# A change to a kernel

A Trainium2 kernel in raw Bass. Each change is traced through the code before it is run; then its result is given, and at the end why.

## The inputs

From the reference program:

~~~python
D_MODEL = 1024
BATCH = 1
SEQ = 1024
DEPTH = 1
CHUNK = 64
N_META = 16
HEAD_DIM = 64
SB_HEADS = 8
SWA_HEADS = 8
SWA_KV_HEADS = 2
SWA_GROUP = SWA_HEADS // SWA_KV_HEADS
SB_WIDTH = SB_HEADS * HEAD_DIM
SWA_WIDTH = SWA_HEADS * HEAD_DIM
SWA_KV_WIDTH = SWA_KV_HEADS * HEAD_DIM
MIX_WIDTH = SB_WIDTH + SWA_WIDTH
IN_WIDTH = 3 * SB_WIDTH + SWA_WIDTH + 2 * SWA_KV_WIDTH
IN_SPLITS = (SB_WIDTH, 2 * SB_WIDTH, 3 * SB_WIDTH, 3 * SB_WIDTH + SWA_WIDTH,
             3 * SB_WIDTH + SWA_WIDTH + SWA_KV_WIDTH)
SB_BLOCK = 128
WINDOW = 128
WINDOW_CHUNKS = WINDOW // CHUNK
ROPE_THETA = 10000.0
PEER_HEADS = 8
PEER_N_KEYS = 128
PEER_N_EXPERTS = PEER_N_KEYS * PEER_N_KEYS
PEER_KEY_DIM = 128
PEER_HALF = PEER_KEY_DIM // 2
PEER_TOPK = 16
PEER_TOKEN_BLOCK = 128
RMS_EPS = 1e-6
kernel_name = 'hybrid_stickbreak_swa_sink_peer_block'
_drawn_inputs = setup_inputs
def setup_inputs(seed: int = 0) -> dict:
    key = jax.random.key(seed)
    ks = jax.random.split(key, 16)
    f32 = jnp.float32
    nrm = lambda k, shape, s: jax.random.normal(k, shape, f32) * s
    return {
        'x': nrm(ks[0], (BATCH, SEQ, D_MODEL), 1.0),
        'meta_tokens': nrm(ks[1], (N_META, D_MODEL), 1.0),
        'ln_mix': 1.0 + nrm(ks[2], (DEPTH, D_MODEL), 0.02),
        'w_in': nrm(ks[3], (DEPTH, D_MODEL, IN_WIDTH), D_MODEL ** -0.5),
        'sb_out_norm': 1.0 + nrm(ks[4], (DEPTH, SB_WIDTH), 0.02),
        'swa_out_norm': 1.0 + nrm(ks[5], (DEPTH, SWA_WIDTH), 0.02),
        'sinks': nrm(ks[6], (DEPTH, SWA_HEADS), 0.5),
        'w_out': nrm(ks[7], (DEPTH, MIX_WIDTH, D_MODEL), MIX_WIDTH ** -0.5),
        'ln_ffn': 1.0 + nrm(ks[8], (DEPTH, D_MODEL), 0.02),
        'peer_query': nrm(ks[9], (DEPTH, D_MODEL, PEER_HEADS * PEER_KEY_DIM), D_MODEL ** -0.5),
        'peer_sub_keys': nrm(ks[10], (DEPTH, PEER_HEADS, 2, PEER_N_KEYS, PEER_HALF), PEER_HALF ** -0.5),
        'expert_u': nrm(ks[11], (DEPTH, PEER_N_EXPERTS, D_MODEL), D_MODEL ** -0.5),
        'expert_v': nrm(ks[12], (DEPTH, PEER_N_EXPERTS, D_MODEL), 0.1),
        'final_norm': 1.0 + nrm(ks[13], (D_MODEL,), 0.02),
    }
def setup_inputs(seed=0):
    import zlib
    import numpy as np
    out = dict(_drawn_inputs(seed))
    spreads = {}
    factors = {'sb_out_norm': 17.387,
     'swa_out_norm': 16.875,
     'sinks': 8.0,
     'ln_ffn': 30.244,
     'final_norm': 7.559}
    for name, (base, spread) in spreads.items():
        noise = np.random.default_rng([zlib.crc32(name.encode()), seed]).standard_normal(out[name].shape)
        drawn = base * np.exp(spread * noise) if base else spread * noise
        out[name] = __import__('jax').numpy.asarray(drawn.astype(out[name].dtype))
    for name, factor in factors.items():
        out[name] = (out[name] * factor).astype(out[name].dtype)
    return out
~~~

## The kernel

This version passes the check below. Parts that the changes do not touch are left out, as marked.

~~~python
from contextlib import ExitStack
import numpy as np
import concourse.bass as bass
from concourse import mybir
F32 = mybir.dt.float32
U32 = mybir.dt.uint32
ALU = mybir.AluOpType
ACT = mybir.ActivationFunctionType
AX = mybir.AxisListType
P = 128
D = 1024
SEQ = 1024
META = 16
HD = 64
HEADS = 8
PAIRS = HEADS // 2
DC = D // P
NT = SEQ // P
L = SEQ + META
QKW = 3 * P
VW = HEADS * HD + P
# ... lines 22 to 27 left out
NKEYS = 128
NEXP = NKEYS * NKEYS
TOPK = 16
PH = 8
K = PH * TOPK
NEG = -1e30
NB = 9
GRP = 2
NG = K // GRP
HALF = P // GRP
SEGS = []
_at = 0
for _a0, _na in ((0, 1), (1, 1), (2, 1), (3, 1), (4, 1), (5, 3), (8, 8)):
    _nb = TOPK // (_a0 + 1)
# ... lines 42 to 47 stand in the diff
def extent(g, j):
    return (P if j < NT else META), (P if j == 2 * g + 1 else 0), (P if 2 * g <= j < NT else 0)
FIRST_UNITS = [(p, j) for c in (0, 2) for j in (1, 0, NT) for p in (c, c + 1)]
FIRST_AT = 11
LATE = {0: (1, group_units(1, 4)), 1: (2, group_units(2, 2)), 3: (3, group_units(3, 2))}
LATE_OF = (0, 1, 1, 3, 3)
LATE_STEP = {0: (3, 2), 1: (2, 1), 3: (3, 2)}
LATE_AT = {f: [28 + LATE_STEP[f][0] * u // LATE_STEP[f][1] for u in range(len(units))]
           for f, (g, units) in LATE.items()}
LOGS, SOFT, LATER = 2, 4, 4
# ... lines 58 to 68 left out
def out_base(b, first):
    return since(0, lambda f: LATE[f][1][-1][0] + 1, b, first)
# ... lines 71 to 77 left out
QA, KA, QB, VA, KV = range(5)
UNIT_KINDS = [(m, p) for p in range(PAIRS) for m in (QA, KA, VA)] + [(KV, 0), (KV, 1)] + [(QB, p) for p in range(PAIRS)]
FRONT_KINDS = [(QB, p) for p in range(PAIRS)] + [(KV, 0)] + [(m, p) for p in range(PAIRS) for m in (QA, KA)]
CHUNKS = ([(m, p, 0, 1) for m, p in FRONT_KINDS] + [(m, p, 1, 2) for m, p in UNIT_KINDS]
          + [(m, p, 2, 4) for m, p in UNIT_KINDS])
NF = len(FRONT_KINDS)
# ... lines 84 to 90 stand in the diff
K_PIECE = {p: i for i, (m, p, tb, c) in enumerate(PIECES) if m == KA and tb == 0}
CHUNK_END = {c: i for i, (m, p, tb, c) in enumerate(PIECES)}
CHUNK_START = {c: i for i, (m, p, tb, c) in reversed(list(enumerate(PIECES)))}
# ... lines 94 to 110 stand in the diff
    return sum(len(parts) for parts in PARTS[:t]) + i + 1
ONE_MORE, NARROW, WIDE = 42, 56, STREAM_BLOCKS * NG
RING = [8, 7, 0, 4, 5, 6, 2, 3]
SLOT, BEFORE, _free = [], [], list(RING)
# ... lines 115 to 123 left out
    BEFORE.append(max((at for at in range(max(0, _G - NB), _G) if SLOT[at] == SLOT[_G]), default=None))
# ... lines 125 to 127 left out
C_IOTA = 6 * P
# ... lines 129 to 133 left out
class Own:
    def __init__(self, engine, semaphore):
        self.engine, self.semaphore, self.n = engine, semaphore, 0
    def link(self, instruction):
        self.n += 1
        instruction.then_inc(self.semaphore, 1)
        self.engine.wait_ge(self.semaphore, self.n)
# ... lines 141 to 145 left out
def block_program(nc, x, meta, w_chunks, w_v, consts, rope_cs, w_out, sinks, ln_ffn, fnorm,
                  w_query, keys_t, experts, out):
    with ExitStack() as ctx:
        def sb(name, words):
            return ctx.enter_context(nc.sbuf_tensor(name, [P, words], F32))
        def sem(name):
            return ctx.enter_context(nc.semaphore(name))
        def scratch(name, shape):
            return nc.dram_tensor(name, shape, F32, kind="Internal").ap()
        def parts(region, sizes):
            at, views = 0, []
# ... lines 157 to 162 left out
        ps = ctx.enter_context(nc.psum_tensor("ps", [P, 8, 512], F32))
# ... lines 164 to 170 left out
        iota = cst[:, C_IOTA:C_IOTA + NC]
# ... lines 172 to 184 left out
        xn0, vall = grid(xn0_v, DC), grid(vall_v, 3)
# ... lines 186 to 213 left out
        pT = pT_v.rearrange("p (a h n) -> p a h n", a=2, h=8)
        s_all = grid(pT_v, 2 * PH)
        ssb = grid(ssb_v[:, 0:HEADS * WIN], HEADS)
        sq = grid(sq_v, 8)
        hnT = grid(sq_v, DC)
        half = TOPK // 2 * NC
        eq_pT, eq_ssb = (
            grid(view[:, 0:2 * step], 2)[:, :, 0:half].rearrange("p u (k n) -> p u k n", n=NC)
            for view, step in ((pT_v, PH * NKEYS), (ssb_v, half)))
        qT = grid(qT_v, PH)
        ob = grid(qT_v[:, 0:512], 4)
        qb_v, vown, oa_v = parts(in_v, [512, P, 512])
        qb = grid(qb_v, 4)
        oa = grid(oa_v, 4)
        topv, topf = grid(topv_v, 16), grid(topf_v, 16)
        topi = grid(topf_v.bitcast(U32), 16)
        cs, ci = grid(cs_v, PH), grid(ci_v, PH)
        tops, posf = grid(tops_v, PH), grid(posf_v, PH)
        pos = grid(posf_v.bitcast(U32), PH)
# ... lines 233 to 261 left out
        r2 = small[:, 44:46]
# ... lines 263 to 278 left out
        consts_in, side_in, wv_in = sem("consts_in"), sem("side_in"), sem("wv_in")
        fnb_in, gain_in = sem("fnb_in"), sem("gain_in")
        xs_out, xs_in = sem("xs_out"), sem("xs_in")
        x_in = [sem(f"x_in{i}") for i in range(NT + 1)]
        squared, scaled, turned, xT_ready = sem("squared"), sem("scaled"), sem("turned"), sem("xT_ready")
        v_summed, v_kept, zeroed = sem("v_summed"), sem("v_kept"), sem("zeroed")
        side_out, v_out, kf_out = sem("side_out"), sem("v_out"), sem("kf_out")
        chunk_in = [sem(f"chunk_in{i}") for i in range(NF + 2)]
        stage_out = [sem(f"stage_out{i}") for i in range(STB)]
        proj_summed, proj_kept, turn_done, rope_done = (
            sem("proj_summed"), sem("proj_kept"), sem("turn_done"), sem("rope_done"))
# ... lines 290 to 296 stand in the diff
            sem("lz_half"), sem("lz_ready"), sem("llog_ready"), sem("lsp_ready"), sem("ltri_done"),
            sem("lacc_ready"), sem("lw_ready"), sem("lw_used"))
        lo_ready, lo_out = sem("lo_ready"), [sem(f"lo_out{i}") for i in range(2)]
        wout_in, wq_in = sem("wout_in"), sem("wq_in")
        wout_scaled = sem("wout_scaled")
        tile_in, score_done, max_ready, exp_ready, p_ready = (
            sem("tile_in"), sem("score_done"), sem("max_ready"), sem("exp_ready"), sem("p_ready"))
        pt_done, pt_kept_a, pt_kept_v, ob_done, ob_ready, ssq_done, r2_ready = (
            sem("pt_done"), sem("pt_kept_a"), sem("pt_kept_v"), sem("ob_done"), sem("ob_ready"),
            sem("ssq_done"), sem("r2_ready"))
        mix_done, h2_ready, h2_squared, hn_ready = (
            sem("mix_done"), sem("h2_ready"), sem("h2_squared"), sem("hn_ready"))
        hnT_done, hnT_kept, qT_done, qT_kept, key_done, key_kept = (
            sem("hnT_done"), sem("hnT_kept"), sem("qT_done"), sem("qT_kept"), sem("key_done"),
            sem("key_kept"))
        oa_in, gate_in, gate_exp, routed = sem("oa_in"), sem("gate_in"), sem("gate_exp"), sem("routed")
        rows_in = [sem(f"rows_in{i}") for i in range(NB)]
        idx_ready, dotted, diag_ready, rows_used = (
            sem("idx_ready"), sem("dotted"), sem("diag_ready"), sem("rows_used"))
        hs_in = sem("hs_in")
        gid_ready = sem("gid_ready")
        h2_copied, h2_free, h3_ready, h3_squared, out_ready, out_done = (
            sem("h2_copied"), sem("h2_free"), sem("h3_ready"), sem("h3_squared"), sem("out_ready"),
            sem("out_done"))
        passed = {}
        for name in ("pe", "act", "dve", "pool", "sp"):
            passed[name] = sem("passed_" + name)
        act_own, dve_own = sem("act_own"), sem("dve_own")
        def gate(eng, name, semaphore, value):
            eng.wait_ge(semaphore, value)
            eng.sem_inc(passed[name], 1)
# ... lines 328 to 330 left out
        def _(sp_eng):
# ... lines 332 to 446 left out
            def late_moves(b, first):
                g, units = LATE[first]
                ub, ob_ = unit_base(b, first), out_base(b, first)
                pairs = units[-1][0] + 1
# ... lines 451 to 465 left out
                at = NG * b + (11 if b else 16)
                for u, (i, j) in enumerate(units):
                    m = u % LKB
                    if u >= 2:
                        piece_moves(at, NG * b + load_group(first, u))
                        at = NG * b + load_group(first, u)
# ... lines 472 to 482 left out
                    else:
                        e.dma_start(grid(lkv[m][:, 0:META], 1), lkm_dram[:, pair_of(i), :]).then_inc(lkv_in[m], 16)
# ... lines 485 to 495 left out
                if b == STREAM_BLOCKS - 1:
                    stored(NP)
                    e.dma_start(fnb[:, :], fnorm.partition_broadcast(P)).then_inc(fnb_in, 16)
                gate(e, "sp", lw_used, ub + len(units))
                load_window(b + 2)
# ... lines 501 to 508 stand in the diff
                e.dma_start(out[P * b:P * b + P, :], h2cur[:, :]).then_inc(out_done, 16)
            for b in range(NT):
                if 0 < b < STREAM_BLOCKS:
                    e.wait_ge(h3_ready, b + 1)
# ... lines 513 to 518 stand in the diff
                    e.sem_inc(h2_free, 1)
                else:
                    piece_moves(0, 12)
# ... lines 522 to 531 left out
            for h in range(2):
                e.wait_ge(out_ready, NT + h)
                cols = slice(D // 2 * h, D // 2 * h + D // 2)
                e.dma_start(out[P * (NT - 1):P * NT, cols], h2cur[:, cols]).then_inc(out_done, 16)
            e.wait_ge(out_done, 16 * NT + 16)
        @block.gpsimd
        def _(pool):
            g = nc.gpsimd
            g.memset(vprev[:, :], 0.0).then_inc(zeroed, 1)
            g.memset(kbcur[:, META:META + CHUNK], 0.0).then_inc(zeroed, 1)
# ... lines 542 to 565 left out
            def add_group(b, late, u):
                at = NG * b + LATE_AT[late][u] + LATER + 4
# ... lines 568 to 595 left out
        def _(act):
            a = nc.scalar
            own = Own(act, act_own)
            link = own.link
# ... lines 600 to 611 left out
            def square_rows(k):
# ... lines 613 to 615 left out
                link(a.activation(pT_v[0:rows, D * (k % 2):D * (k % 2) + D], xt_of[n][0:rows, :], ACT.Square,
                                  accum_out=nssq[0:rows, k:k + 1]))
                rsqrt_of(nr[0:rows, k:k + 1], nssq[0:rows, k:k + 1], D).then_inc(squared, 1)
            def keep_values(k):
                n, rows = ((0, P), (1, P), (2, META))[k]
# ... lines 621 to 627 stand in the diff
                else:
                    a.activation(vall[0:rows, n, 0:512], ps[0:rows, 7, :], ACT.Copy)
                    own_values = (vown[:, :], vall[:, 1, 512:VW])[k]
                    a.activation(own_values, ps[0:rows, 6, 0:P], ACT.Copy).then_inc(v_kept, 1)
            for k in range(5):
                square_rows(k)
            def keep_piece(i):
# ... lines 635 to 637 left out
                sums = piece_sums(i, w)
                if tb == 0 and m in (QA, KA):
                    into = (q_first if m == QA else k_first)[:, p, :]
                elif tb == 0 and m == KV:
                    into = kb_first
                else:
                    s = STAGED.index(i)
                    into = stage[s % STB]
# ... lines 646 to 648 left out
                if m == QB and tb == 0:
                    a.activation(qb[:, p, :], sums[:, 0:P], ACT.Copy, scale=scale)
                    into, sums = into[:, 0:P], sums[:, P:GW]
# ... lines 652 to 654 left out
                a.activation(into, sums, ACT.Copy, scale=scale).then_inc(proj_kept, 1)
# ... lines 656 to 690 left out
            def tile_step(step, t):
# ... lines 692 to 703 left out
                elif step == "ob":
                    act.wait_ge(ob_done, t + 1)
                    a.activation(sq[:, 4:8, :], grid(ps[:, 6, :], 4), ACT.Square)
                    a.activation(ob[:, :, :], grid(ps[:, 6, :], 4), ACT.Copy).then_inc(ob_kept, 1)
                elif step == "oa":
# ... lines 709 to 712 left out
                    a.activation(sq[:, 0:4, :], oa[:, :, :], ACT.Square).then_inc(ob_ready, 1)
# ... lines 714 to 719 left out
                elif step == "ob_r2":
                    act.wait_ge(ob_summed, 1)
                    rsqrt_of(r2[:, 1:2], ps[:, 1, 0:1], HEADS * HD).then_inc(ob_scaled, 1)
                elif step == "r2":
                    act.wait_ge(ssq_done, t + 1)
                    if t:
                        rsqrt_mean(r2, ps[:, 7, 0:2], HEADS * HD).then_inc(r2_ready, 1)
                    else:
                        rsqrt_of(r2[:, 0:1], ps[:, 7, 0:1], HEADS * HD).then_inc(r2_ready, 1)
                elif step == "hnT":
                    for i in range(2):
                        act.wait_ge(hnT_done, 2 * t + i + 1)
                        a.activation(hnT[:, 4 * i:4 * i + 4, :], grid(ps[:, 2 + i, :], 4), ACT.Copy
                                     ).then_inc(hnT_kept, 1)
                elif step == "q0":
# ... lines 735 to 741 stand in the diff
                    i = step[1]
                    act.wait_ge(qT_done, PH * t + 4 * i + 4)
                    h = 1 if t == 0 and i == 0 else 0
                    a.activation(qT[:, 4 * i + h:4 * i + 4, :], grid(ps[:, 4 + i, :], 4)[:, h:4, :], ACT.Copy
                                 ).then_inc(qT_kept, 1)
                elif step[0] == "keys":
                    for m, (i, bank) in enumerate(KEY_PARTS[step[1]]):
                        act.wait_ge(key_done, 4 * t + 2 * step[1] + m + 1)
                        h = 1 if t == 0 and step[1] == 0 else 0
                        a.activation(s_all[:, 4 * i + h:4 * i + 4, :], grid(ps[:, bank, :], 4)[:, h:4, :], ACT.Copy
                                     ).then_inc(key_kept, 1)
                elif step[0] == "gexp":
# ... lines 754 to 760 stand in the diff
                    keep_piece(PIECE_AT[s - 1])
                if s + 5 < len(TILES):
                    square_rows(s + 5)
# ... lines 764 to 778 left out
                    tile_step(("qT", 0), 0)
                    tile_step(("keys", 0), 0)
                if s == 24:
                    tile_step(("qT", 1), 0)
                    tile_step(("keys", 1), 0)
                if FIRST_AT <= s < FIRST_AT + DC:
                    c = (4, 5, 6, 7, 0, 1, 2, 3)[s - FIRST_AT]
                    if s == FIRST_AT:
                        act.wait_ge(wout_in, 16 * DC)
                    last = a.activation(wout[:, c, :], wout[:, c, :], ACT.Copy, scale=mixgain[:, c:c + 1])
                    if c in (7, 1, 3):
# ... lines 790 to 798 stand in the diff
                act.wait_ge(h3_ready, b + 2)
                link(a.activation(qT_v[:, :], h2cur[:, :], ACT.Square, accum_out=r4[:, 0:1]))
                if b < NT - 1:
                    log_exp_table()
                rsqrt_of(r4[:, 1:2], r4[:, 0:1], D).then_inc(h3_squared, 1)
            def experts_of(b, more, late=None):
                for n in range(NG):
                    act.wait_ge(dotted, K * b + GRP * (n + 1))
                    link(a.activation(actv[:, GRP * n:GRP * n + GRP], actv[:, GRP * n:GRP * n + GRP], ACT.Gelu))
                    act.wait_ge(gid_ready, NG * b + n + 1)
# ... lines 809 to 830 left out
        def _(dve):
            v = nc.vector
            own = Own(dve, dve_own)
            link = own.link
# ... lines 835 to 853 left out
            def keep_turned(k):
                n = TILES[k]
                rows = P if n < NT else META
                if n < 2 or n == NT:
                    at = P * n if n < NT else GW
                    into = xn0[:, :, at:at + rows]
                else:
                    into = xnT[:, n // 2 - 1, :, P * (n % 2):P * (n % 2) + P]
# ... lines 862 to 897 left out
            def late_softplus(b, first, u):
                g, units = LATE[first]
                r, c0, own_ = extent(g, units[u][1])
                sp = lsp3[u % 3][0:r, :, :]
                dve.wait_ge(llog_ready, unit_base(b, first) + u + 1)
                softplus(u, sp, sp[:, :, c0:GW], bank(u, r, c0), c0, own_)
            def late_out(b, first, i):
                if i >= 2:
                    dve.wait_ge(lo_out[i % 2], 8 * (out_base(b, first) + i - i % 2))
# ... lines 907 to 920 left out
            def top8(values, places, scores, rows):
                for row in rows:
                    last = v.max(values[:, row, 0:8], scores[:, row, :])
                link(last)
                for row in rows:
                    last = v.max_index(places[:, row, 0:8], values[:, row, 0:8], scores[:, row, :])
                link(last)
            def next8(values, places, scores, rows):
                for row in rows:
                    last = v.match_replace(scores[:, row, :], values[:, row, 0:8], scores[:, row, :], -3e38)
                link(last)
                for row in rows:
                    last = v.max(values[:, row, 8:16], scores[:, row, :])
                link(last)
                for row in rows:
                    last = v.max_index(places[:, row, 8:16], values[:, row, 8:16], scores[:, row, :])
                link(last)
# ... lines 938 to 951 stand in the diff
                if step == "rope":
                    k0 = META if t else 0
                    dve.wait_ge(tile_in, 16 + 80 * t)
# ... lines 955 to 964 left out
                elif step == "mask":
                    dve.wait_ge(score_done, t + 1)
                    if t >= 2 and t - 2 < len(LATE_OF):
                        first = LATE_OF[t - 2]
                        stored = out_base(t - 2, first) + LATE[first][1][-1][0] + 1
                        dve.wait_ge(lo_out[0], 8 * stored)
                        dve.wait_ge(lo_out[1], 8 * stored)
# ... lines 972 to 979 left out
                    v.tensor_scalar(nmx, mx, -1.0, None, ALU.mult).then_inc(max_ready, 1)
# ... lines 981 to 991 left out
                elif step == "ob_add":
# ... lines 993 to 997 left out
                    for i, bank in ((0, 6), (1, 0)):
                        v.scalar_tensor_tensor(out=hg[:, i, :], in0=ps[:, bank, :], scalar=r2[:, 1:2], in1=hg[:, i, :],
                                               op0=ALU.mult, op1=ALU.add).then_inc(ob_added, 1)
# ... lines 1001 to 1014 left out
                elif step == "h2":
# ... lines 1016 to 1020 left out
                    v.scalar_tensor_tensor(out=hg, in0=ps[:, 4:6, :], scalar=r2[:, 1:2], in1=hg,
                                           op0=ALU.mult, op1=ALU.add).then_inc(h2_ready, 1)
                elif step == "hn":
                    dve.wait_ge(h2_squared, t + 1)
                    polish(r3[:, 1:2], r3[:, 0:1], D)
                    for cols in (slice(0, D // 2), slice(D // 2, D)) if t == 0 else (slice(0, D),):
                        v.scalar_tensor_tensor(out=hnn[:, cols], in0=hs[:, cols], scalar=r3[:, 1:2], in1=lnb[:, cols],
                                               op0=ALU.mult, op1=ALU.mult).then_inc(hn_ready, 1)
                elif step[0] in ("scores", "numbers"):
                    h0, h1 = PARTS[t][step[1]]
# ... lines 1031 to 1045 stand in the diff
                    v.tensor_tensor(gn3[:, heads, :], tops[:, heads, :],
                                    tops[:, heads, 0:1].to_broadcast([P, h1 - h0, TOPK]), ALU.subtract
                                    ).then_inc(gate_in, 1)
                    if (t, step[1]) == (0, 0):
                        look_up(0, 1, 1, eq_ssb)
                        spread(idx[0], idxf, TOPK // 2, TOPK).then_inc(idx_ready, 1)
                    else:
                        spread(idx[t % 2], idxf, TOPK * h0, TOPK * h1).then_inc(idx_ready, 1)
                elif step[0] == "routed":
                    h0, h1 = PARTS[t][step[1]]
                    heads = slice(h0, h1)
                    dve.wait_ge(gate_exp, part_number(t, step[1]))
                    link(v.tensor_reduce(gsum[:, heads], gn3[:, heads, :], AX.X, ALU.add))
                    link(v.reciprocal(gsum[:, heads], gsum[:, heads]))
                    link(v.tensor_tensor(gn3[:, heads, :], gn3[:, heads, :],
# ... lines 1061 to 1076 stand in the diff
                    h = step[1]
                    look_up(h, 0, 2, eq_pT if (h < PH // 2 if t else h in (2, 3)) else eq_ssb)
                elif step[0] == "pick":
                    tile_step(("best", step[1]), t)
# ... lines 1081 to 1087 stand in the diff
                at_first.update({(30, 31, 33, 34)[h]: ("top", h), 37 + 3 * h: ("best", h), 38 + 3 * h: ("look", h)})
# ... lines 1089 to 1104 stand in the diff
                    dve.wait_ge(lw_used, len(FIRST_UNITS) * c // 8)
                    first_out(c // 2 - 2)
                    first_out(c // 2 - 1)
                if 0 <= c < len(FIRST_UNITS) // 2:
# ... lines 1109 to 1115 stand in the diff
                        dve.wait_ge(proj_summed, NF)
                        dve.wait_ge(hn_ready, 2)
# ... lines 1118 to 1120 left out
            def add_rows(b):
                dve.wait_ge(rows_used, K * b + K + NB)
                hg = h2cur[:, :].rearrange("p (a n) -> p a n", a=2)
                v.tensor_tensor(hg, ps[:, 0:2, :], hg, ALU.add).then_inc(h3_ready, 1)
            def finish(b):
# ... lines 1126 to 1133 left out
                for h in range(2 if b == NT - 1 else 1):
                    cols = slice(D // 2 * h, D // 2 * h + D // 2) if b == NT - 1 else slice(0, D)
                    v.scalar_tensor_tensor(out=h2cur[:, cols], in0=h2cur[:, cols], scalar=r4[:, 1:2], in1=gain[:, cols],
                                           op0=ALU.mult, op1=ALU.mult).then_inc(out_ready, 1)
            def gated_ident(m):
                b, n = m // NG, m % NG
                for i, (h0, h1) in enumerate(PARTS[b]):
                    if n == TOPK // GRP * h0:
                        dve.wait_ge(routed, part_number(b, i))
                if m >= 3:
                    dve.wait_ge(diag_ready, GRP * (m - 2))
                v.tensor_tensor(gid[m % 3][:, :, :], ident64.unsqueeze(1).to_broadcast([P, GRP, HALF]),
                                gates[b % 2][:, GRP * n:GRP * n + GRP].unsqueeze(2).to_broadcast([P, GRP, HALF]),
                                ALU.mult).then_inc(gid_ready, 1)
# ... lines 1148 to 1188 left out
        def _(pe):
            t_ = nc.tensor
# ... lines 1191 to 1205 left out
            def sum_values(k):
                at, rows = ((0, P), (P, P), (GW, META))[k]
                if k == 0:
                    pe.wait_ge(wv_in, 16)
                    pe.wait_ge(rope_done, 1)
                else:
                    pe.wait_ge(v_kept, k)
# ... lines 1213 to 1219 stand in the diff
                        for c in range(DC):
                            last = t_.matmul(ps[0:rows, bank, 0:w], xn0[:, c, at:at + rows], wv[:, c, c0:c0 + w],
                                             start=c == 0, stop=c == DC - 1)
                last.then_inc(v_summed, 1)
            def sum_piece(i):
# ... lines 1225 to 1227 left out
                if i in (0, 4, NF):
                    gate(pe, "pe", xT_ready, {0: 2, 4: 3, NF: 5}[i])
                if i == NF + NU:
                    gate(pe, "pe", xs_in, 16)
                if i == NF + 1:
# ... lines 1233 to 1240 stand in the diff
                    at = STREAM_GROUPS[i - NH]
                    after = STREAM_GROUPS[i - NH - 1] if i > NH else -1
                    if i == NH:
# ... lines 1244 to 1304 left out
            def first_weigh(u):
                p, j = FIRST_UNITS[u]
                r, c0, own = extent(0, j)
# ... lines 1308 to 1315 stand in the diff
                g, units = LATE[first]
                i, j = units[u]
                r, c0, own = extent(g, j)
# ... lines 1319 to 1352 left out
            def tile_step(step, t):
# ... lines 1354 to 1386 left out
                elif step == "pv":
# ... lines 1388 to 1391 left out
                    for h in range(2):
                        cols = slice(HD * h, HD * h + HD)
# ... lines 1394 to 1412 left out
                elif step[0] == "mix":
# ... lines 1414 to 1416 left out
                    into = 2 + i
# ... lines 1418 to 1421 left out
                    if t == 0 and i == 2:
                        pe.wait_ge(ob_kept, 1)
                        into = 6
                    if t == 0 and i == 3:
                        pe.wait_ge(proj_kept, NF + 1)
                        into = 0
# ... lines 1428 to 1441 left out
                elif step[0] == "query":
# ... lines 1443 to 1446 left out
                    into = ps[:, 7, 0:P] if (t, h) == (0, 0) else ps[:, 4 + h // 4, P * (h % 4):P * (h % 4) + P]
# ... lines 1448 to 1454 left out
                elif step == "key0":
                    pe.wait_ge(q0_kept, 1)
                    pe.wait_ge(proj_kept, NF + 3)
# ... lines 1458 to 1460 left out
                    last.then_inc(key0_done, 1)
                elif step[0] == "keys":
                    if 0 < t <= STREAM_BLOCKS and step[1]:
                        gate(pe, "pe", proj_kept, pieces_by(NG * (t - 1) + KEYS_AT))
                    pe.wait_ge(qT_kept, 2 * t + 1 + step[1])
                    for i, bank in KEY_PARTS[step[1]]:
                        rows = slice(HD * (i // 2), HD * (i // 2) + HD)
                        if bank == 7 and t == 0:
                            gate(pe, "pe", key0_kept, 1)
                        for h in range(1 if t == 0 and step[1] == 0 else 0, 4):
# ... lines 1471 to 1477 stand in the diff
                   24: [("query", h) for h in range(5, PH)] + [("keys", 1)]}
            idle_products(11)
            for k in range(2):
# ... lines 1481 to 1505 left out
            at = {1: ["turn"], 3: ["scores"], 7: ["pT"], 9: ["pv"], 10: [("mix", 0)], 11: [("mix", 1)], 12: ["ssq", ("mix", 2)],
# ... lines 1507 to 1509 left out
            at_first = {0: ["turn"], 3: ["scores"], 10: ["pT"], 12: ["pv"], 13: [("mix", 0)], 14: [("mix", 1)], 15: ["ssq", ("mix", 2)],
# ... lines 1511 to 1570 left out
def kernel(x, meta_tokens, ln_mix, w_in, sb_out_norm, swa_out_norm, sinks, w_out, ln_ffn, peer_query,
# ... lines 1572 to 1598 left out
    for name, array in given:
        arrays["in_" + name] = np.ascontiguousarray(array)
        args.append(nc.dram_tensor("in_" + name, array.shape, F32, kind="ExternalInput").ap())
# ... lines 1602 to 1605 left out
~~~

## The check

Each version is built for the chip and then run in the instruction-level simulator with its race detector on. The run must end, and the outputs must be finite and agree with the reference within bounds. A version can fail by a data race, a semaphore race, a deadlock, NaN or inf, wrong values, a read of memory that it has not written, or a refusal by the build. The simulator fills memory that was never written with NaN and refuses most reads of bytes that still belong to an earlier tile.

## Change 1, to the kernel above

~~~diff
--- before.py
+++ after.py
@@ -42,6 +42,10 @@
     SEGS.append((_a0, _na, _nb, _at))
     _at += _na * _nb
 NC = _at
+LEAD, NL = [], 0
+for _a0, _na, _nb in ((0, 1, 8), (1, 1, 4), (2, 1, 2), (3, 1, 2), (4, 4, 1)):
+    LEAD.append((_a0, _na, _nb, NL))
+    NL += _na * _nb
 GW = 2 * P
 def group_units(g, pairs):
     return [(i, j) for i in range(pairs) for j in list(range(2 * g + 1, -1, -1)) + [NT]]
@@ -84,7 +88,7 @@
 NU = len(UNIT_KINDS)
 PIECES = [(m, p, tb, c) for c, (m, p, t0, t1) in enumerate(CHUNKS) for tb in range(t0, t1)]
 NP = len(PIECES)
-NH = NF + 5
+NH = NF + 4
 SPARE = NF + 11
 STB = 4
 STAGED = [i for i, (m, p, tb, c) in enumerate(PIECES) if m == QB or tb]
@@ -94,17 +98,17 @@
 CHUNK_HOME = [c if c < NF else NF + ((c - NF) % 2 if c < SPARE else 1) for c in range(len(CHUNKS))]
 NEXT_CHUNK = {c: next((a for a in range(max(c + 1, NF), len(CHUNKS)) if CHUNK_HOME[a] == CHUNK_HOME[c]), None)
               for c in range(NF, len(CHUNKS))}
-FRONT_AT = list(range(13)) + [14, 17, 20, 25, 26]
+FRONT_AT = list(range(13)) + [14, 17, 20, 25]
 PIECE_AT = dict(zip(FRONT_AT, range(NH)))
 NS = max(PIECE_AT) + 1
-STREAM_GROUPS = ([1, 2, 4, 6, 7, 8, 9, 11, 13, 21, 23, 33, 35] + [NG + n for n in (0, 1, 4, 5, 9, 10, 17, 18, 21, 22, 25, 26, 33, 34, 43, 44, 53, 54)]
-                 + [2 * NG + n for n in (0, 1, 4, 5, 9, 10, 17, 18, 21, 22, 25, 26, 33, 34, 43, 44, 51, 52)])
+STREAM_GROUPS = ([0, 1, 2, 4, 6, 7, 8, 9, 11, 13, 21, 23, 33, 35]
+                 + [NG * b + n for b in (1, 2) for n in (0, 1, 4, 5, 9, 10, 17, 18, 21, 22, 25, 26, 33, 35, 43, 45, 51, 53)])
 STREAM_AT = {n: NH + k for k, n in enumerate(STREAM_GROUPS)}
 STREAM_BLOCKS = 3
 SSQ_AT, KEYS_AT = (15, 12, 12), 29
 def pieces_by(n):
     return NH + sum(at <= n for at in STREAM_GROUPS)
-PIECE_BANK = [i % 2 for i in range(NF)] + [0, 1, 1, 0, 1] + [7] * (NP - NH)
+PIECE_BANK = [i % 2 for i in range(NF)] + [0, 1, 1, 0] + [7] * (NP - NH)
 PIECE_BEFORE = [max((j for j in range(i) if PIECE_BANK[j] == PIECE_BANK[i]), default=None) for i in range(NP)]
 PARTS = [((0, 1), (1, 2), (2, 4), (4, 6), (6, 8))] + [((0, 4), (4, 8))] * (NT - 1)
 def part_number(t, i):
@@ -290,7 +294,7 @@
         oa_first, fo_out = sem("oa_first"), sem("fo_out")
         kb_out, idx_half = sem("kb_out"), sem("idx_half")
         ob_kept, ob_summed, ob_scaled, ob_added = sem("ob_kept"), sem("ob_summed"), sem("ob_scaled"), sem("ob_added")
-        q0_kept, key0_done, key0_kept = sem("q0_kept"), sem("key0_done"), sem("key0_kept")
+        q0_kept, key0_done, key0_kept, key0_read = sem("q0_kept"), sem("key0_done"), sem("key0_kept"), sem("key0_read")
         eps_set = sem("eps_set")
         lq_in, lkv_in = [sem(f"lq_in{i}") for i in range(2)], [sem(f"lkv_in{i}") for i in range(LKB)]
         lz_half, lz_ready, llog_ready, lsp_ready, ltri_done, lacc_ready, lw_ready, lw_used = (
@@ -501,8 +505,10 @@
                 for p in range(pairs):
                     if last_of(first, p) + LKB >= len(units):
                         store_out(p)
-                gate(e, "sp", lo_out[0], 8 * (ob_ + pairs))
-                gate(e, "sp", lo_out[1], 8 * (ob_ + pairs))
+            def late_half(b, first):
+                stored_out = out_base(b, first) + LATE[first][1][-1][0] + 1
+                gate(e, "sp", lo_out[0], 8 * stored_out)
+                gate(e, "sp", lo_out[1], 8 * stored_out)
                 load_first_half(b + 2)
             def store_block(b):
                 e.wait_ge(out_ready, b + 1)
@@ -513,6 +519,8 @@
                     e.dma_start(hnn[:, :], fnorm.partition_broadcast(P)).then_inc(gain_in, 16)
                     piece_moves(NG * b, NG * b + 2)
                 if b:
+                    if b - 1 < len(LATE_OF):
+                        late_half(b - 1, LATE_OF[b - 1])
                     store_block(b - 1)
                     piece_moves(NG * b + 2, NG * b + 6)
                     e.wait_ge(out_done, 16 * b)
@@ -621,7 +629,7 @@
                 act.wait_ge(v_summed, k + 1)
                 if k == 2:
                     far, cut = ps[HALF:HALF + META, 6, :], VW // 2
-                    a.activation(vall[0:META, 2, 0:cut], ps[0:META, 7, 0:cut], ACT.Copy)
+                    a.activation(vall[0:META, 2, 0:cut], ps[0:META, 6, 0:cut], ACT.Copy)
                     a.activation(vall[0:META, 2, cut:512], far[:, 0:512 - cut], ACT.Copy)
                     act.wait_ge(zeroed, 2)
                     a.activation(vprev[0:META, :], far[:, 512 - cut:VW - cut], ACT.Copy).then_inc(v_kept, 1)
@@ -735,7 +743,7 @@
                     act.wait_ge(qT_done, 1)
                     a.activation(qT[:, 0, :], ps[:, 7, 0:P], ACT.Copy).then_inc(q0_kept, 1)
                 elif step == "key0":
-                    act.wait_ge(key0_done, 1)
+                    act.wait_ge(key0_read, 1)
                     a.activation(s_all[:, 0, :], ps[:, 1, 0:P], ACT.Copy)
                     a.activation(s_all[:, PH, :], ps[:, 7, 0:P], ACT.Copy).then_inc(key0_kept, 1)
                 elif step[0] == "qT":
@@ -754,7 +762,7 @@
                     h0, h1 = PARTS[t][step[1]]
                     act.wait_ge(gate_in, part_number(t, step[1]))
                     a.activation(gn[:, TOPK * h0:TOPK * h1], gn[:, TOPK * h0:TOPK * h1], ACT.Exp).then_inc(gate_exp, 1)
-            at0 = {9: ["exp", ("V", 0)], 10: ["pT"], 11: [("V", 1)], 12: [("V", 2)], 14: ["ob"], 16: ["ob_r2"], 19: ["oa", "r2"],
+            at0 = {9: ["exp", ("V", 0)], 10: ["pT"], 11: [("V", 1)], 13: [("V", 2)], 14: ["ob"], 16: ["ob_r2"], 19: ["oa", "r2"],
                    20: ["h2sq"], 22: ["hnT"], 23: ["q0", "key0"], 25: [("gexp", 0)]}
             for s in range(NS + 1):
                 if s - 1 in PIECE_AT:
@@ -790,9 +798,9 @@
                         last.then_inc(wout_scaled, 1)
             at = {5: "exp", 8: "pT", 10: "ob", 11: "oa", 13: "r2", 16: "h2sq", 19: "hnT", 24: ("qT", 0),
                   26: ("keys", 0), 28: ("qT", 1), 30: ("keys", 1), 50: ("gexp", 0)}
-            at_first = {7: "exp", 12: "pT", 14: "ob", 15: "oa", 17: "r2", 20: "h2sq", 23: "hnT", 26: ("qT", 0),
+            at_first = {6: "exp", 12: "pT", 14: "ob", 15: "oa", 17: "r2", 20: "h2sq", 23: "hnT", 26: ("qT", 0),
                         28: ("keys", 0), 29: ("qT", 1), 30: ("keys", 1), 50: ("gexp", 0)}
-            own_first, own_at = {2: ("gexp", 1), 10: ("gexp", 2), 21: ("gexp", 3), 31: ("gexp", 4)}, {23: ("gexp", 1)}
+            own_first, own_at = {5: ("gexp", 1), 12: ("gexp", 2), 21: ("gexp", 3), 31: ("gexp", 4)}, {23: ("gexp", 1)}
             def finish(b):
                 if b == NT - 1:
                     log_exp_table()
@@ -938,14 +946,26 @@
             def top16(values, places, scores, rows):
                 top8(values, places, scores, rows)
                 next8(values, places, scores, rows)
-            def look_up(h, half0, halves, eq):
+            def number(heads, second, cols):
+                v.tensor_copy(topf[:, second, cols], topi[:, second, cols])
+                link(v.tensor_copy(topf[:, heads, cols], topi[:, heads, cols]))
+                link(v.tensor_scalar(topf[:, heads, cols], topf[:, heads, cols], float(NKEYS), None, ALU.mult))
+            def pair_up(into, both, heads, second, segments):
+                n = heads.stop - heads.start
+                for a0, na, nb, at in segments:
+                    last = v.tensor_tensor(
+                        into[:, heads, at:at + na * nb].rearrange("p h (a b) -> p h a b", a=na),
+                        both[:, heads, a0:a0 + na].unsqueeze(3).to_broadcast([P, n, na, nb]),
+                        both[:, second, 0:nb].unsqueeze(2).to_broadcast([P, n, na, nb]), ALU.add)
+                link(last)
+            def look_up(h, half0, halves, eq, among=NC):
                 cols = slice(TOPK // 2 * half0, TOPK // 2 * (half0 + halves))
                 link(v.tensor_copy(posf[:, h, cols], pos[:, h, cols]))
-                every = [P, halves, TOPK // 2, NC]
-                eq = eq[:, 0:halves]
-                link(v.tensor_tensor(eq, iota.unsqueeze(1).unsqueeze(1).to_broadcast(every),
+                every = [P, halves, TOPK // 2, among]
+                eq = eq[:, 0:halves, :, 0:among]
+                link(v.tensor_tensor(eq, iota[:, 0:among].unsqueeze(1).unsqueeze(1).to_broadcast(every),
                                      grid(posf[:, h, cols], halves).unsqueeze(3).to_broadcast(every), ALU.is_equal))
-                link(v.tensor_tensor(eq, eq, ci[:, h, :].unsqueeze(1).unsqueeze(1).to_broadcast(every), ALU.mult))
+                link(v.tensor_tensor(eq, eq, ci[:, h, 0:among].unsqueeze(1).unsqueeze(1).to_broadcast(every), ALU.mult))
                 link(v.tensor_reduce(grid(idxf3[:, h, cols], halves), eq, AX.X, ALU.add))
             dve.wait_ge(side_in, 16 * N_SIDE)
             def tile_step(step, t):
@@ -1031,15 +1051,8 @@
                     heads, second = slice(h0, h1), slice(PH + h0, PH + h1)
                     both, into = (topv, cs) if step[0] == "scores" else (topf, ci)
                     if step[0] == "numbers":
-                        v.tensor_copy(topf[:, second, :], topi[:, second, :])
-                        link(v.tensor_copy(topf[:, heads, :], topi[:, heads, :]))
-                        link(v.tensor_scalar(topf[:, heads, :], topf[:, heads, :], float(NKEYS), None, ALU.mult))
-                    for a0, na, nb, at in SEGS:
-                        last = v.tensor_tensor(
-                            into[:, heads, at:at + na * nb].rearrange("p h (a b) -> p h a b", a=na),
-                            both[:, heads, a0:a0 + na].unsqueeze(3).to_broadcast([P, h1 - h0, na, nb]),
-                            both[:, second, 0:nb].unsqueeze(2).to_broadcast([P, h1 - h0, na, nb]), ALU.add)
-                    link(last)
+                        number(heads, second, slice(TOPK // 2 if (t, h0) == (0, 0) else 0, TOPK))
+                    pair_up(into, both, heads, second, SEGS)
                 elif step[0] == "gate":
                     h0, h1 = PARTS[t][step[1]]
                     heads = slice(h0, h1)
@@ -1061,16 +1074,27 @@
                                          gsum[:, heads].unsqueeze(2).to_broadcast([P, h1 - h0, TOPK]), ALU.mult))
                     spread(gates[t % 2], gn, TOPK * h0, TOPK * h1).then_inc(routed, 1)
                 elif step[0] == "top":
-                    if t == 0 and step[1] == 0:
-                        gate(dve, "dve", key0_kept, 1)
-                    elif step[1] % 4 == 0 or (t, step[1]) == (0, 1):
+                    if step[1] % 4 == 0 or (t, step[1]) == (0, 1):
                         gate(dve, "dve", key_kept, 4 * t + 2 + 2 * (step[1] // 4))
                     top16(topv, topi, s_all, (step[1], PH + step[1]))
                 elif step[0] == "open":
-                    top8(tops, pos, cs, (0,))
-                    look_up(0, 0, 1, eq_ssb)
+                    gate(dve, "dve", key0_done, 1)
+                    for row, sums in ((0, ps[:, 1, 0:P]), (PH, ps[:, 7, 0:P])):
+                        last = v.max(topv[:, row, 0:8], sums)
+                    link(last)
+                    for row, sums in ((0, ps[:, 1, 0:P]), (PH, ps[:, 7, 0:P])):
+                        last = v.max_index(topi[:, row, 0:8], topv[:, row, 0:8], sums)
+                    last.then_inc(key0_read, 1)
+                    dve.wait_ge(key0_read, 1)
+                    heads, second = slice(0, 1), slice(PH, PH + 1)
+                    pair_up(cs, topv, heads, second, LEAD)
+                    number(heads, second, slice(0, TOPK // 2))
+                    pair_up(ci, topf, heads, second, LEAD)
+                    top8(tops, pos, cs[:, :, 0:NL], (0,))
+                    look_up(0, 0, 1, eq_ssb, NL)
                     spread(idx[0], idxf, 0, TOPK // 2).then_inc(idx_half, 1)
-                    next8(tops, pos, cs, (0,))
+                    gate(dve, "dve", key0_kept, 1)
+                    next8(topv, topi, s_all, (0, PH))
                 elif step[0] == "best":
                     top16(tops, pos, cs, (step[1],))
                 elif step[0] == "look":
@@ -1081,7 +1105,7 @@
                     tile_step(("look", step[1]), t)
             at = {2: "rope", 4: "mask", 6: "norm", 8: "pT", 14: "r2", 15: "h2", 17: "hn", 33: ("scores", 0), 34: ("numbers", 0),
                   49: ("gate", 0), 52: ("routed", 0)}
-            at_first = {1: "rope", 5: "mask", 9: "norm", 12: "pT", 18: "r2", 19: "h2", 21: "hn", 35: ("scores", 0),
+            at_first = {1: "rope", 5: "mask", 7: "norm", 12: "pT", 18: "r2", 19: "h2", 21: "hn", 35: ("scores", 0),
                         36: ("numbers", 0), 49: ("gate", 0), 52: ("routed", 0)}
             for h in range(4):
                 at.update({(27, 28, 30, 31)[h]: ("top", h), 36 + 4 * h: ("pick", h)})
@@ -1089,16 +1113,17 @@
             at_own = {1: [("top", 4)], 5: [("top", 5)], 7: [("top", 6)], 10: [("top", 7)], 11: [("scores", 1)],
                       12: [("numbers", 1)], 13: [("pick", 4)], 16: [("pick", 5)], 18: [("pick", 6)], 20: [("pick", 7)],
                       21: [("gate", 1)], 25: [("routed", 1)]}
-            own_first = {0: [("look", 1)], 1: [("gate", 1)], 2: [("top", 2)], 3: [("top", 3)],
-                         4: [("routed", 1), ("scores", 2), ("numbers", 2)], 6: [("best", 2), ("best", 3)],
-                         7: [("look", 2)], 8: [("look", 3)], 9: [("gate", 2)], 10: [("top", 4)], 11: [("routed", 2)],
-                         13: [("top", 5)], 14: [("scores", 3), ("numbers", 3)], 15: [("best", 4), ("best", 5)],
-                         16: [("look", 4)], 17: [("look", 5)], 18: [("gate", 3)], 20: [("top", 6)], 22: [("top", 7)],
+            own_first = {0: [("top", 1)], 2: [("scores", 1), ("numbers", 1), ("best", 1)], 3: [("look", 1)],
+                         4: [("gate", 1), ("top", 2)], 6: [("top", 3), ("routed", 1)], 7: [("scores", 2), ("numbers", 2)],
+                         8: [("best", 2), ("best", 3)], 9: [("look", 2)], 10: [("look", 3)], 11: [("gate", 2)],
+                         13: [("routed", 2), ("top", 4)], 14: [("top", 5)], 15: [("scores", 3), ("numbers", 3)],
+                         16: [("best", 4), ("best", 5)], 17: [("look", 4)], 18: [("look", 5)],
+                         20: [("gate", 3), ("top", 6)], 22: [("top", 7)],
                          23: [("scores", 4), ("numbers", 4)], 24: [("routed", 3)], 25: [("best", 6), ("best", 7)],
                          26: [("look", 6)], 27: [("look", 7)], 28: [("gate", 4)], 32: [("routed", 4)]}
             at0 = {7: "rope", 8: "mask", 9: "norm", 10: "pT", 17: "ob_add", 20: "r2", 21: "h2", 22: "hn", 23: "repeat",
-                   24: ("top", 0), 25: ("scores", 0), 26: ("numbers", 0), 27: ("open", 0), 28: ("gate", 0),
-                   29: ("top", 1), 30: ("routed", 0), 31: ("scores", 1), 32: ("numbers", 1), 33: ("best", 1)}
+                   24: ("open", 0), 25: ("scores", 0), 26: ("numbers", 0), 27: ("best", 0), 28: ("gate", 0),
+                   29: ("routed", 0)}
             for s in range(max(at0) + 1):
                 c = s - FIRST_AT
                 if c in (4, 8):
@@ -1109,7 +1134,7 @@
                     first_softplus(2 * c)
                     first_softplus(2 * c + 1)
                 if s in at0:
-                    if at0[s] == ("top", 0):
+                    if at0[s] == ("open", 0):
                         dve.wait_ge(kf_out, 16 * 2 * PAIRS)
                         dve.wait_ge(kb_out, 16)
                     if at0[s] == "repeat":
@@ -1213,7 +1238,7 @@
                 if k == 2:
                     for c in range(DC):
                         for i in range(2):
-                            last = t_.matmul(ps[HALF * i:HALF * i + META, 7 - i, 0:VW // 2], xn0[:, c, at:at + META],
+                            last = t_.matmul(ps[HALF * i:HALF * i + META, 6, 0:VW // 2], xn0[:, c, at:at + META],
                                              wv[:, c, VW // 2 * i:VW // 2 * i + VW // 2], start=c == 0, stop=c == DC - 1)
                 else:
                     for bank, c0, w in ((7, 0, 512), (6, 512, P)):
@@ -1233,8 +1258,6 @@
                     gate(pe, "pe", ob_added, 1)
                 if i == NF + 3:
                     gate(pe, "pe", ob_added, 2)
-                if i == NF + 4:
-                    gate(pe, "pe", key0_kept, 1)
                 if PIECE_BEFORE[i] is not None:
                     gate(pe, "pe", proj_kept, PIECE_BEFORE[i] + 1)
                 if i >= NH:
@@ -1308,8 +1331,8 @@
                 if u == len(FIRST_UNITS) // 2:
                     gate(pe, "pe", oa_first, 2)
                 gate(pe, "pe", lw_ready, u + 1)
-                if u == 0:
-                    gate(pe, "pe", v_kept, 3)
+                if u in (0, 4):
+                    gate(pe, "pe", v_kept, 2 if u == 0 else 3)
                 unit_weigh(ps[:, 7, GW * (p % 2):GW * (p % 2) + GW], c0, r, vall[:, min(j, 2), P * p:P * p + P],
                            grid(fw[:, u % 2, :], 2), j == 1 and p % 2 == 0, j == NT)
             def late_scores(b, first, u, h):
@@ -1471,7 +1494,7 @@
                             last = t_.matmul(ps[:, bank, P * h:P * h + P], qT[rows, 4 * (i % 2) + h, :],
                                              keysT[rows, 4 * (i % 2) + h, :], start=True, stop=True)
                         last.then_inc(key_done, 1)
-            at0 = {7: ["turn"], 8: ["scores"], 9: [("V", 0)], 10: ["pT"], 11: [("V", 1)], 12: [("V", 2)], 14: ["pv"],
+            at0 = {7: ["turn"], 8: ["scores"], 9: [("V", 0)], 10: ["pT"], 11: [("V", 1)], 13: [("V", 2)], 14: ["pv"],
                    15: ["ob_sum", ("mix", 2)], 16: [("mix", 3)], 18: [("mix", 0, 0, 2), ("mix", 1, 0, 2)],
                    19: ["ssq", ("mix", 0, 2, 4), ("mix", 1, 2, 4)], 22: ["hnT"],
                    23: [("query", 0), ("query", 1, 0, 2), "key0", ("query", 1, 2, DC), ("query", 2), ("query", 3), ("query", 4), ("keys", 0)],
~~~

### Trace

1. The hunks, in order.
 - `LEAD`, `NL`: a short candidate table for head 0.
 - `NH = NF + 4`, `FRONT_AT`, `STREAM_GROUPS`, `PIECE_BANK`: one front piece (bank 1) becomes a stream piece (bank 7) at group 0, and some groups move.
 - New semaphore `key0_read`.
 - SP: the `lo_out` gates and `load_first_half(b + 2)` move to `late_half`, run in the next block.
 - Values `k == 2`: bank 7 becomes bank 6, slot 12 becomes 13 on ACT and PE.
 - ACT `key0` waits `key0_read`; `exp` and `gexp` slots move.
 - DVE: `number`, `pair_up`, `look_up(among)`, a new `open`; the schedules `own_first`, `at_first`, `at0`.
 - PE: the gate for piece `NF + 4` goes; `first_weigh` waits `v_kept` at u = 0 and u = 4.

2. Counts. `FRONT_KINDS` has 4+1+8 = 13, so NF = 13, NH = 17. `FRONT_AT` has 13+4 = 17 entries. `UNIT_KINDS` has 18, so NP = 13+18+36 = 67. `STREAM_GROUPS` has 14+18+18 = 50, and 17+50 = 67. `PIECE_BANK` is 13+4+50 = 67. NS = 26, so ACT's `range(NS + 1)` reaches 26: piece 16 is kept there (`s - 1 = 25`), and ACT's last `at0` key is 25. Counts agree.

3. Does `LEAD` hold every pair that can be in the top 8? A pair (a, b) needs (a+1)(b+1) <= 8. a=0: 8, a=1: 4, a=2: 2, a=3: 2, a=4..7: 1 each. NL = 20, offsets 0, 8, 12, 14, 16. Complete, and it uses only the first 8 of each list.

4. Do the in-place index views survive two passes? `topi` is `topf_v.bitcast(U32)`. `open` writes `topi[:, row, 0:8]`, then `number(..., slice(0, 8))` turns columns 0:8 into floats, times 128 for the head row. `next8(topv, topi, s_all, (0, PH))` writes columns 8:16 only. Step 26 calls `number` with `slice(TOPK // 2 ..., TOPK)` for (t, h0) = (0, 0), hence 8:16 only. No column is converted twice. Head 1 has h0 = 1 and takes 0:16.

5. `pos` is in place too. `open` fills 0:8 and `look_up(0, 0, 1, eq_ssb, NL)` converts them; `best` 0 at step 27 rewrites all 16 from the full `cs`; `look_up(0, 1, 1, eq_ssb)` converts 8:16. `ci` holds `LEAD` order for the first lookup and `SEGS` order from step 26 on, so each lookup meets the order its positions came from. The `idx` first half stays from `open`.

6. `open` on the chip. `v.max` reads `ps[:, 1, 0:P]`: one PSUM input, fp32. `max_index` has one PSUM and one SBUF input; the Trainium skill's PSUM page excludes its load-and-find pair from the two-PSUM-input limit, and here only one is PSUM. The max results pass `link`; the index results pass `dve.wait_ge(key0_read, 1)`. In `number`, the second copy's link covers the earlier one on the in-order engine. Each chained step is linked, which the VectorE page asks of a same-engine read after write.

7. Bank sharing on 1 and 7. PE writes, `key0_done`; DVE reads after `gate(dve, "dve", key0_done, 1)`; ACT copies after `key0_read`; DVE then waits `key0_kept` before `next8`. The engines are serial on these banks. Who writes bank 1 next? The gate that preceded piece NF+4 is gone with the piece. PE keeps `if bank == 7 and t == 0: gate(pe, "pe", key0_kept, 1)` in `keys`, which is before the experts' products. That requires `KEY_PARTS` to use bank 7, which the line implies.

8. Can ACT now block in a ring? ACT `key0` (s = 23) waits DVE step 24. DVE before it needs `hn` (ACT's `h2sq` at 20), `proj_summed` NF, and the `kf_out` and `kb_out` stores of front pieces. None needs ACT past `q0`: PE's `key0` waits `q0_kept`, which precedes. PE's `keys` 0 waits `qT_kept`, later, and nothing in DVE's `open` needs it. No ring.

9. Values in bank 6. For k = 2 the outputs are partitions 0:16 and 64:80 of bank 6, columns 0:320, interleaved, each with `start=c == 0`. Does one start clear the other? The PSUM page limits the clear to the bank times the quadrants written; 0:16 is quadrant 0 and 64:80 is quadrant 2. Independent. PE waits `v_kept` 2 first, so the k = 1 reads are over. ACT reads 0:320 in both places: `0:cut`, then `far[:, 0:192]` and `far[:, 192:320]`. All written.

10. `first_weigh`. The first six units: (0,1),(1,1),(0,0),(1,0),(0,NT),(1,NT). `vall[:, min(j, 2)]` reads index 1 or 0 for u = 0..3, kept by `v_kept` 2, and index 2 first at u = 4, gated at 3. Bank 7 was last read for values at k = 1, also `v_kept` 2. Could u = 4 be issued by PE before `("V", 2)` at s = 13? DVE gives softplus of unit 4 at c = 2, s = 13, and weighing follows it by further engines. The PE lines that place it are left out, but a weigh before its own softplus slot would not fit this pipeline.

11. `repeat` waits `proj_summed` NF, which may precede V2 at slot 13. DVE has by then waited `lw_used` 12//2 = 6 at c = 4, from PE work that includes u = 4, itself behind `v_kept` 3. Ordered.

12. Block 0 schedule. `mask` 5, ACT `exp` 6, `norm` 7: each follows its producer. Part 1: `gate` 4, `gexp` 5, `routed` 6, wanted at n = 8. Part 2: 11, 12, 13, wanted at n = 16. Part 3: 20, 21, 24, at 32. Part 4: 28, 31, 32, at 48. ACT group 5 needs `dotted` and `gid_ready` for groups up to 5, before DVE's `routed` in group 6 if that group's dots lead. No ring.

13. Scratch aliases. `eq_pT` covers words 0..399 and 1024..1423, the `s_all` rows 0..3 and 8..11. Looks 2 and 3 at 9 and 10 use it, after `top` 3 at 6. `look` 1 at 3 uses `eq_ssb`, before the tile-1 mask at 5; `look` 4 at 17 comes after PE's `pT` at 10. `top` 4 moves from 10 to 13, past `pT` at 12. Does `pT` overwrite row 4? `top` 5, 6 and 7 already stood at 13, 20 and 22 with rows of the same region, so tile 1's `pT` has to leave those rows whole; its destination is in left-out lines, so row 4 alone is not closed by a printed line.

14. `late_half`. `stored_out` equals the old `ob_ + pairs`; each `lo_out` gets 16 per store on half the pairs, so the value is exact. For b = 1 it follows `h3_ready` 2 and `piece_moves(64, 66)`. The load feeds the stored stick-breaking half; ACT's `oa` slot is 11 or later. If the load signals `tile_in` instead, DVE's `rope` at group 2 would wait on it, still behind groups 0 and 1 only. The body of `load_first_half` is left out. It is issued later than before, so against the earlier users of its buffer it only gains order.

15. Stream groups. Late units of blocks 1 and 2 run at 28 + 2u, even; pieces move to 33, 35, 43, 45, 51, 53, odd. `pieces_by` and `piece_moves` are computed from the list. `piece_moves(0, 12)` includes group 0. Bank 7 for piece NH lies behind `if i == NH:`, whose body is left out.

16. Weighing. No printed line fails. The riskiest new access is DVE reading banks 1 and 7 in `open`, closed by `gate(dve, "dve", key0_done, 1)` before and `act.wait_ge(key0_read, 1)` after. The open places are the `top` 4 alias and the SP ordering, with a hang or wrong values as the alternatives. The forecast is a pass.

Verdict before the run: it passes the check (chance of passing: 74 in 100).

### Result

The version passed the check.

## Why change 1 passed

A near version failed with a data race:

~~~text
PsumBankConflict: PSUM bank conflict (core 0): DVE READ(ps) and the earlier Activation READ(ps) both use PSUM bank 1, partitions 0-31, and nothing orders them: the earlier instruction is Activation instruction #137 and engine DVE is only synchronized with Activation instructions through #136.
Prior Instruction I-6507 : ACT Activation wait:S[key0_done]>=1 out=[dt.float32@r_wk_set:[[12320, 128], [1, 128]]] in=[dt.float32@ps_set+512:[[4096, 128], [1, 128]], 0, 1, 0] func=ActivationFunctionType.Copy 
Current Instruction I-11834 : DVE Max out=[dt.float32@r_wk_set+9344:[[12320, 128], [1, 8]]] in=[dt.float32@ps_set+512:[[4096, 128], [1, 128]]] 
~~~

From that version to this one:

~~~diff
--- before.py
+++ after.py
@@ -744,5 +744,5 @@
                     a.activation(qT[:, 0, :], ps[:, 7, 0:P], ACT.Copy).then_inc(q0_kept, 1)
                 elif step == "key0":
-                    act.wait_ge(key0_done, 1)
+                    act.wait_ge(key0_read, 1)
                     a.activation(s_all[:, 0, :], ps[:, 1, 0:P], ACT.Copy)
                     a.activation(s_all[:, PH, :], ps[:, 7, 0:P], ACT.Copy).then_inc(key0_kept, 1)
@@ -1115,5 +1115,5 @@
                       21: [("gate", 1)], 25: [("routed", 1)]}
             own_first = {0: [("top", 1)], 2: [("scores", 1), ("numbers", 1), ("best", 1)], 3: [("look", 1)],
-                         4: [("gate", 1), ("top", 2)], 6: [("routed", 1), ("top", 3)], 7: [("scores", 2), ("numbers", 2)],
+                         4: [("gate", 1), ("top", 2)], 6: [("top", 3), ("routed", 1)], 7: [("scores", 2), ("numbers", 2)],
                          8: [("best", 2), ("best", 3)], 9: [("look", 2)], 10: [("look", 3)], 11: [("gate", 2)],
                          13: [("routed", 2), ("top", 4)], 14: [("top", 5)], 15: [("scores", 3), ("numbers", 3)],
@@ -1491,5 +1491,4 @@
                         if bank == 7 and t == 0:
                             gate(pe, "pe", key0_kept, 1)
-                            gate(pe, "pe", key0_read, 1)
                         for h in range(1 if t == 0 and step[1] == 0 else 0, 4):
                             last = t_.matmul(ps[:, bank, P * h:P * h + P], qT[rows, 4 * (i % 2) + h, :],
~~~

The easiest place to break is `open`, where DVE now reads the key sums straight out of banks 1 and 7 while ACT's `key0` step copies the same columns to `s_all`. PE's `key0_done` releases DVE's `v.max` and `v.max_index`. ACT's copies are held by `act.wait_ge(key0_read, 1)`, which `last.then_inc(key0_read, 1)` raises after the last of those reads. DVE takes the copies up only after `gate(dve, "dve", key0_kept, 1)`, so the two engines use the banks in turn.

The near version had `act.wait_ge(key0_done, 1)` there. One PE signal freed both engines, and the checker stopped at DVE Max I-11834 against ACT I-6507: both read `ps_set+512`, bank 1, with nothing ordering them. Its guard `gate(pe, "pe", key0_read, 1)` held back only PE's later writes, never ACT. Once ACT waits on `key0_read`, `key0_kept` implies that DVE's reads are done, so PE's remaining gate on `key0_kept` covers both readers and the second could go.

The rule is in the message and agrees with the Trainium skill's page on PSUM: two engines on one bank and quadrant collide even when both only read. That page measured the ScalarE-read with VectorE-read pair raising the error on trn2; this kernel on a chip is not run.

The trace in hindsight. Step 7 decided it, with step 16 naming the right access and both waits around it. A statement in step 15 is false. Step 15: "pieces move to 33, 35, 43, 45, 51, 53"; in both blocks 33 and 43 already stood. In block 1 53 stood too and 54 gave way to 51; in block 2 51 stood and 52 became 53; 34 and 44 became 35 and 45 in both.

Steps 7, 10, 12, 13, 14 and 15 leaned partly on left-out lines: `KEY_PARTS`, where PE places the weighing, the dots' place in DVE's loop, tile 1's `pT` destination, `load_first_half`, and the body under `if i == NH:`. For the simulator, the pass settles the row 4 alias and the SP ordering that step 16 left open.

To carry over. When a second engine starts reading a PSUM bank directly, check that one of the two readers waits for the other and not merely for the shared producer, since two reads of one bank and quadrant also collide.
